# A change to a kernel

A Trainium2 kernel in raw Bass. Each change is traced through the code before it is run; then its result is given, and at the end why.

## The inputs

From the reference program:

~~~python
D_MODEL = 1024
BATCH = 1
SEQ = 2048
DEPTH = 1
CHUNK = 64
Q_BLOCK = 128
EPS = 1e-6
NEG_INF = -1e30
ATT_HEADS = 8
ATT_KV_HEADS = 2
ATT_HEAD_DIM = 64
ATT_Q_WIDTH = ATT_HEADS * ATT_HEAD_DIM
ATT_KV_WIDTH = ATT_KV_HEADS * ATT_HEAD_DIM
IDX_HEADS = 8
IDX_DIM = 32
TOPK_MAX = 256
ROPE_THETA = 500000.0
ROPE_FRACTION = 4
MLSTM_HEADS = 4
MLSTM_HEAD_DIM = 128
MLSTM_WIDTH = MLSTM_HEADS * MLSTM_HEAD_DIM
CONV_WIDTH = 4
N_GROUPS = 4
EXPERTS_PER_GROUP = 8
N_EXPERTS = N_GROUPS * EXPERTS_PER_GROUP
TOP_K_EXPERTS = 2
D_EXPERT = 512
MOE_BLOCK = 128
SPLIT_SIZES = (ATT_Q_WIDTH, ATT_KV_WIDTH, ATT_KV_WIDTH,
               IDX_HEADS * IDX_DIM, IDX_DIM, IDX_HEADS,
               MLSTM_WIDTH, MLSTM_WIDTH, MLSTM_WIDTH, MLSTM_WIDTH,
               MLSTM_HEADS, MLSTM_HEADS,
               D_MODEL, D_MODEL)
D_IN_PROJ = sum(SPLIT_SIZES)
kernel_name = 'hybrid_dsa_mlstm_hmoe_block'
~~~

The reference program's inputs, by name, type and shape:

~~~text
x: float32 [1, 2048, 1024]
positions: int32 [1, 2048]
g_norm_mix: float32 [1, 1024]
w_in: float32 [1, 1024, 5168]
g_q_att: float32 [1, 64]
g_k_att: float32 [1, 64]
w_conv_mlstm: float32 [1, 4, 1024]
b_conv_mlstm: float32 [1, 1024]
b_igate: float32 [1, 4]
b_fgate: float32 [1, 4]
g_norm_mlstm_out: float32 [1, 512]
w_proj_att: float32 [1, 512, 1024]
w_proj_mlstm: float32 [1, 512, 1024]
w_out: float32 [1, 1024, 1024]
g_norm_moe: float32 [1, 1024]
w_router_group: float32 [1, 1024, 4]
b_router_group: float32 [1, 4]
w_router_expert: float32 [1, 1024, 32]
b_router_expert: float32 [1, 32]
w_exp_gate: float32 [1, 32, 1024, 512]
w_exp_up: float32 [1, 32, 1024, 512]
w_exp_down: float32 [1, 32, 512, 1024]
~~~

## The kernel

This version passes the check below. Parts that the changes do not touch are left out, as marked.

~~~python
import math
from contextlib import ExitStack
import concourse.bass as bass
from concourse import mybir
import numpy as np
F32 = mybir.dt.float32
F32R = mybir.dt.float32r
BF16 = mybir.dt.bfloat16
I32 = mybir.dt.int32
U32 = mybir.dt.uint32
ALU = mybir.AluOpType
ACT = mybir.ActivationFunctionType
AX = mybir.AxisListType
P = 128
SEQ, DM = 2048, 1024
NT = SEQ // P
KT = DM // P
# ... lines 18 to 21 left out
AH, AKV, AD = 8, 2, 64
IH, ID = 8, 32
TOPK = 256
CONV = 4
MH, MD = 4, 128
NG, EG, DE = 4, 8, 512
NE = NG * EG
# ... lines 29 to 36 left out
NBLK = 63
# ... lines 38 to 43 left out
        self.eng, self.sem, self.done, self.at, self.k = eng, sem, 0, 0, 0
# ... lines 45 to 70 left out
        def sem(name):
            held.append(nc.alloc_semaphore(prefix + name))
            if name in first:
                nc.gpsimd.sem_inc(held[-1], START)
            return held[-1]
# ... lines 76 to 81 left out
def hold(eng, held):
    eng.sem_inc(held, 1)
def identity(nc, pool, tile, sem):
    nc.gpsimd.memset(tile, 0.0).then_inc(sem, 1)
    pool.wait_ge(sem, 1)
    nc.gpsimd.affine_select(out=tile, in_=tile, compare_op=ALU.not_equal, fill=1.0, base=0,
# ... lines 88 to 94 stand in the diff
    NR, W, NGRP = NG + NE, 512, SEQ // 512
    TILES = W // P
    ORDER = [4, 5, 6, 7, 0, 1, 2, 3]
    LASTM = NGRP * KT - 1
    with ExitStack() as c:
# ... lines 100 to 143 stand in the diff
                    sp.wait_ge(s_ok, u - 1)
                sp.dma_start(gt[:, b, :, :], pg.d["projT"][C_GA:C_GA + 2 * DM, g * W:(g + 1) * W].rearrange("(z r) n -> r z n", z=2)[m * P:(m + 1) * P]
                             ).then_inc(g_in[b], 16)
# ... lines 147 to 197 stand in the diff
                for t in range(TILES * g, TILES * (g + 1)):
                    if t + 2 < NT:
# ... lines 200 to 206 stand in the diff
            nc.gpsimd.memset(eps[:, :], EPS).then_inc(setup, 1)
# ... lines 208 to 214 stand in the diff
                pool.dma_start(x1_d[rows, :], X[:, b, :]).then_inc(st1[b], 16)
                pool.wait_ge(xn_ok, t + 1)
                pool.dma_start(xn_d[rows, :], XN[:, b, :]).then_inc(stn[b], 16)
# ... lines 218 to 221 left out
        def _(act):
            def proj_weights(u):
                b = u % 2
                act.wait_ge(p_in[b], 32 * (u // 2 + 1))
                if u >= 2:
                    act.wait_ge(mm, u - 1)
                nc.scalar.copy(p_hi[:, b, :, :], PR[:, b, :, :]).then_inc(ph, 1)
            def rows(g, at):
                for x in at:
                    k = ORDER[x]
                    if k < 4:
                        act.wait_ge(n_ok, 4 * g + k + 1)
                    else:
                        act.wait_ge(y_in[k], 16 * (g + 1))
                    if g:
                        act.wait_ge(mm, KT * g)
                    nc.scalar.copy(y_hi[:, k, :], REC[:, k, :] if k < 4 else YR[:, k - 4, :]).then_inc(yh, 1)
            def merged(u):
                g, m = divmod(u, KT)
                act.wait_ge(s_ok, u + 1)
                if g:
                    act.wait_ge(out_ps, TILES * g)
                nc.scalar.copy(m_hi[:, m, :], MR[:, u % 2, :]).then_inc(mh, 1)
            def transposed(t):
                for z in range(2):
# ... lines 247 to 252 stand in the diff
                act.wait_ge(x1_ok, t + 1)
                if t:
                    act.wait_ge(sq_ok, t)
                if t >= 2:
                    act.wait_ge(rs_ok, t - 1)
                nc.scalar.activation(SQ[:, :], X[:, b, :], ACT.Square, accum_out=ss[:, b:b + 1]).then_inc(sq_ok, 1)
                act.wait_ge(sq_ok, t + 1)
                nc.scalar.activation(rt[:, b:b + 1], ss[:, b:b + 1], ACT.Sqrt, bias=eps[:, :], scale=1.0 / DM).then_inc(rt_ok, 1)
# ... lines 261 to 263 left out
            for g in range(NGRP):
                for m in range(KT):
                    u = g * KT + m
                    if u < LASTM:
                        proj_weights(u + 1)
                    act.wait_ge(g_in[u % 2], 16 * (u // 2 + 1))
                    nc.scalar.activation(gt[:, u % 2, :, :], gt[:, u % 2, :, :], ACT.Tanh, scale=0.5).then_inc(tg_ok, 1)
                    if m:
# ... lines 272 to 278 stand in the diff
                    if g + 1 < NGRP:
# ... lines 280 to 287 stand in the diff
            def proj_weights(u):
                b = u % 2
                dve.wait_ge(ph, u + 1)
                if u >= 2:
                    dve.wait_ge(mm, u - 1)
                v.tensor_tensor(p_lo[:, b, :, :], PR[:, b, :, :], p_hi[:, b, :, :].bitcast(F32), ALU.subtract).then_inc(pl, 1)
            def normed(g):
                dve.wait_ge(rec_in, 32 * (g + 1))
# ... lines 296 to 298 left out
            def rows(g, at):
                for x in at:
                    k = ORDER[x]
                    dve.wait_ge(yh, 8 * g + x + 1)
                    raw = REC[:, k, :] if k < 4 else YR[:, k - 4, :]
                    if g:
                        dve.wait_ge(mm, KT * g)
                    v.tensor_tensor(y_lo[:, k, :], raw, y_hi[:, k, :].bitcast(F32), ALU.subtract).then_inc(yl, 1)
# ... lines 307 to 318 left out
            def merged(u):
                g, m = divmod(u, KT)
                dve.wait_ge(mh, u + 1)
                if g:
                    dve.wait_ge(out_ps, TILES * g)
# ... lines 324 to 330 stand in the diff
                dve.wait_ge(x_in[b], 16 * (t // 2 + 1))
                v.scalar_tensor_tensor(out=X[:, b, :], in0=po[:, :], scalar=0.5, in1=X[:, b, :], op0=ALU.mult, op1=ALU.add).then_inc(x1_ok, 1)
                dve.wait_ge(rt_ok, t + 1)
                v.reciprocal(rs[:, b:b + 1], rt[:, b:b + 1]).then_inc(rs_ok, 1)
# ... lines 335 to 341 stand in the diff
            rows(0, range(0, 4))
            normed(0)
# ... lines 344 to 349 stand in the diff
                    if u < LASTM:
                        proj_weights(u + 1)
                    if m:
# ... lines 353 to 363 stand in the diff
                        if x == 2:
                            normed(g + 1)
                        rows(g + 1, range(2 * x, 2 * x + 2))
# ... lines 367 to 371 left out
        def _(pe):
            def merge(u):
                g, b = u // KT, u % 2
                pe.wait_ge(pl, u + 1)
                if u >= 2:
                    pe.wait_ge(a_ok, u - 1)
                for x, k in enumerate(ORDER):
                    if u % KT == 0:
                        pe.wait_ge(yl, 8 * g + x + 1)
                    for r, (w, y) in enumerate(((p_hi, y_hi), (p_hi, y_lo), (p_lo, y_hi))):
                        last = nc.tensor.matmul(pm[:, b, k // 4, :], w[:, b, k, :], y[:, k, :], start=(k % 4 == 0 and r == 0), stop=(k % 4 == 3 and r == 2))
# ... lines 383 to 393 stand in the diff
                if t:
                    pe.wait_ge(lg_ok, t)
                for k in range(KT):
                    last = nc.tensor.matmul(pr[:, 0:NR], XT[:, k, :], WR[:, k, :], start=(k == 0), stop=(k == KT - 1))
                last.then_inc(lg_ps, 1)
            def product(t):
# ... lines 400 to 417 left out
                if t:
                    router(t - 1)
            pe.wait_ge(setup, 2)
            for g in range(NGRP):
# ... lines 422 to 434 stand in the diff
    NU = KT + KH
# ... lines 436 to 450 stand in the diff
        psX = c.enter_context(nc.psum_tensor("e_pX", [P, KT, P], F32))
        psG = c.enter_context(nc.psum_tensor("e_pG", [P, 2, DE], F32))
        psH = c.enter_context(nc.psum_tensor("e_pH", [P, KH, P], F32))
        psY = c.enter_context(nc.psum_tensor("e_pY", [P, DM], F32))
# ... lines 455 to 468 left out
        OB = OB.rearrange("p (t e) -> p t e", e=NE)
        assert at <= ROOM * DM
        gm, gs, m1, m2, mt, df, xp, dn = (sb(n, [P, NT, 1]) for n in ("gm", "gs", "m1", "m2", "mt", "df", "exp_df", "dn"))
        nb, be, bs, le, ef = sb("nb", [P, NE]), sb("blocks_end", [P, NE]), sb("bs", [P, 1, NE]), sb("le", [P, NE]), sb("ef", [P, 1])
        SLf, BLf, ROWf = (sb(n, [P, 2 * NT, 1]) for n in ("slf", "blf", "rowf"))
# ... lines 474 to 481 stand in the diff
        (r_set, own, ex_in, ex_ok, cnt_in, cnt_ps, ef_in, ef_ps, be_ok, hot_ok, blk_ok, row_ok, tab_ps, tab_ok) = (sem("r_" + n) for n in (
            "set", "own", "ex_in", "ex_ok", "cnt_in", "cnt_ps", "ef_in", "ef_ps", "be_ok", "hot_ok", "blk_ok", "row_ok", "tab_ps", "tab_ok"))
# ... lines 484 to 486 left out
        (setup, gh, gl, dh, dl, xt_ps, xh_ok, xl_ok, gu_ps, sg_ok, h_ok, ht_ps, hh_ok, hl_ok, y_ps, ya_ok, yv_ok) = (
            sem(n) for n in ("setup", "gate_up_hi", "gate_up_lo", "down_hi", "down_lo", "xt_ps", "xh_ok", "xl_ok", "gu_ps", "sg_ok", "h_ok", "ht_ps",
                             "hh_ok", "hl_ok", "y_ps", "ya_ok", "yv_ok"))
        ix_ok = sem("ix_ok")
        x_in, y_st = pg.sw_sem("e_x_in"), pg.sw_sem("e_y_st", primed=True)
        block = c.enter_context(nc.Block())
        wg, wu, wd = i["w_exp_gate"], i["w_exp_up"], i["w_exp_down"]
# ... lines 494 to 498 left out
        def _(sp):
            def load_gate_up(e, cond, last=None):
                for u in range(KT):
# ... lines 502 to 504 left out
                    sp.dma_start(raw[:, u, 0:DE], wg[bass.ds(e, 1), u * P:(u + 1) * P, :].rearrange("o p n -> (o p) n"), **cond).then_inc(w_in[u], 16)
                    sp.dma_start(raw[:, u, DE:2 * DE], wu[bass.ds(e, 1), u * P:(u + 1) * P, :].rearrange("o p n -> (o p) n"), **cond).then_inc(w_in[u], 16)
            def load_down(e, cond, last=None):
                for k in range(KH):
# ... lines 509 to 515 stand in the diff
            sp.wait_ge(t4_ok, 1)
            sp.dma_start(gate_d.rearrange("(t p) c -> p t c", p=P), T4[:, :, :]).then_inc(t4_st, 16)
# ... lines 518 to 534 left out
        def _(pool):
# ... lines 536 to 570 left out
            def targets(n, b):
                g.tensor_copy(to[:, b:b + 1], TO[:, bass.ds(n, 1)]).then_inc(to_ok, 1)
            def add_rows(n, b):
                pool.wait_ge(to_ok, n + 1)
                hold(pool, held)
# ... lines 576 to 582 stand in the diff
            indices(1, 1)
# ... lines 584 to 629 left out
        def _(pe):
# ... lines 631 to 694 left out
        def _(act):
# ... lines 696 to 705 left out
            def rows(n):
                act.wait_ge(xt_ps, n + 1)
                act.wait_ge(gu_ps, n * KT)
                nc.scalar.copy(x_hi[:, :, :], psX[:, :, :]).then_inc(xh_ok, 1)
            def gate_up_weights(n, lo, hi, first=False):
                for u in range(lo, hi):
# ... lines 712 to 714 left out
                    nc.scalar.copy(w_hi[:, u, :], raw[:, u, :]).then_inc(gh, 1)
            def gate(n):
                act.wait_ge(gu_ps, n * KT + KT)
                act.wait_ge(h_ok, n)
                nc.scalar.activation(SG[:, :], psG[:, 0, :], ACT.Silu).then_inc(sg_ok, 1)
            def down_operands(n):
                act.wait_ge(ht_ps, n + 1)
                act.wait_ge(y_ps, n + START)
# ... lines 723 to 729 stand in the diff
                nc.scalar.copy(Y[:, 0:512], psY[:, 0:512]).then_inc(ya_ok, 1)
            act.wait_ge(xt_ps, 1)
            nc.scalar.copy(x_hi[:, :, :], psX[:, :, :]).then_inc(xh_ok, 1)
# ... lines 733 to 753 left out
        def _(dve):
# ... lines 755 to 819 left out
            for k in range(2):
                part = slice(k * NT, (k + 1) * NT)
# ... lines 822 to 840 left out
            def rows(n):
                dve.wait_ge(xh_ok, n + 1)
                nc.vector.tensor_tensor(x_lo[:, :, :], psX[:, :, :], x_hi[:, :, :].bitcast(F32), ALU.subtract).then_inc(xl_ok, 1)
            def gate_up_weights(n, lo, hi):
                for u in range(lo, hi):
                    dve.wait_ge(gh, n * KT + (u + 1))
                    nc.vector.tensor_tensor(w_lo[:, u, :], raw[:, u, :], w_hi[:, u, :].bitcast(F32), ALU.subtract).then_inc(gl, 1)
            def hidden(n, b):
# ... lines 849 to 851 left out
                nc.vector.scalar_tensor_tensor(out=H[:, :], in0=psG[:, 1, :], scalar=GT[:, b, :], in1=SG[:, :], op0=ALU.mult, op1=ALU.mult).then_inc(h_ok, 1)
            def down_operands(n):
                dve.wait_ge(hh_ok, n + 1)
# ... lines 855 to 861 stand in the diff
                nc.vector.tensor_copy(Y[:, 512:], psY[:, 512:]).then_inc(yv_ok, 1)
            rows(0)
# ... lines 864 to 883 left out
def layout(a):
    out = {n: np.ascontiguousarray(v[0]) for n, v in a.items()}
    out["positions"] = np.ascontiguousarray(out["positions"].reshape(NT, P).T)
    out["b_igate"] = np.repeat(out["b_igate"], NT).reshape(MH * NT, 1)
# ... lines 888 to 893 stand in the diff
         ((0, 4), (2, 5), (3, 6), (1, 7)),
         ((0, 8), (2, 9), (3, 10), (1, 11)),
         ((0, 12), (2, 13), (3, 14), (1, 15)))
ORDER = (6, 7, 8, 4, 0, 1, 2, 3, 5, 9)
HEAD = len(ORDER)
# ... lines 899 to 902 left out
IDX, KEY, ROPED, PLAIN = 8, 12, 32, 36
# ... lines 904 to 911 left out
        sem = pg.semaphores(c)
        w_v = i["w_in"].rearrange("(k p) n -> p k n", p=P)
        head_operands(pg, c, sem, h_hi, h_lo, w_v, w_raw, w_hi, w_lo)
def head_operands(pg, c, sem, h_hi, h_lo, w_v, w_raw, w_hi, w_lo):
    nc, i = pg.nc, pg.i
    sb = lambda n, s, d=F32: c.enter_context(nc.sbuf_tensor("a_" + n, s, d))
    TAB, CE = sb("tables", [P, 4, SEQ]), sb("expanded", [P, 2, 4, P])
    X, T1, T2, SQ = sb("x", [P, 3, 512]), sb("t1", [P, 2, 512]), sb("t2", [P, 512]), sb("sq", [P, 3, 512])
    HI, LO = sb("hi", [P, 2, 512], F32R), sb("lo", [P, 2, 512], F32R)
# ... lines 921 to 928 left out
    (loads, setup, sin_arg, sin_ok, ce_ok, wh_ok, wl_ok, unit_ok, x_ok, ev_ok, t1_ok, rot_ok, t2_ok, aux_ps, aux_ok, y_ok, hi_ok, lo_ok, own_v, own_p) = (
        sem("a_" + n) for n in ("loads", "setup", "sin_arg", "sin_ok", "expanded_ok", "w_hi_ok", "w_lo_ok", "unit_ok", "x_ok", "unit_out_ok", "t1_ok",
                                "rot_ok", "t2_ok", "aux_ps", "aux_ok", "y_ok", "hi_ok", "lo_ok", "own_v", "own_p"))
# ... lines 932 to 936 left out
    ss, rt, rs = (IWs[:, 4 * z:4 * z + 4, :].rearrange("p t h -> p (t h)") for z in range(3))
    XT = 8
    x_t = TAB[:, :, :].rearrange("p a (b n) -> p (a b) n", n=DM)
    h_t = [SQ[:, 0:2, :].rearrange("p a n -> p (a n)"), HI[:, :, :].rearrange("p a n -> p (a n)").bitcast(F32)]
    gain = LO[:, :, :].rearrange("p a n -> p (a n)").bitcast(F32)
    junk = rot[:, :, :].rearrange("p a n -> p (a n)")
    w_in, consts, ident_ok, eps_ok, table_ok = (sem(n) for n in ("w_in", "p1_consts", "p1_ident", "p1_eps", "p1_table"))
# ... lines 944 to 956 left out
    def _(sp):
# ... lines 958 to 961 left out
        def store(u):
# ... lines 963 to 969 left out
            for s, part in enumerate((HI, LO)):
# ... lines 971 to 978 left out
                rows = ID if IDX <= u < KEY else P
# ... lines 980 to 1018 left out
    def _(pool):
# ... lines 1020 to 1042 left out
    def _(pe):
# ... lines 1044 to 1106 left out
    def _(act):
        def weights(m):
            act.wait_ge(w_in, 16 * m + 16)
            if m >= 2:
                act.wait_ge(unit_ok, NCH * (m - 1))
            nc.scalar.copy(w_hi[:, m % 2, :, :], w_raw[:, :, :]).then_inc(wh_ok, 1)
# ... lines 1113 to 1198 left out
    def _(dve):
        v = nc.vector
        own = Steps(dve, own_v)
        def weights(m):
            dve.wait_ge(wh_ok, m + 1)
            v.tensor_tensor(w_lo[:, m % 2, :, :], w_raw[:, :, :], w_hi[:, m % 2, :, :].bitcast(F32), ALU.subtract).then_inc(wl_ok, 1)
# ... lines 1205 to 1271 left out
        A, K, KH, KL = ang[:, :, :], kk[:, :, :], kh[:, :, :], kl[:, :, :]
# ... lines 1273 to 1277 left out
        for part, turn in ((KH, TURN1), (KL, TURN1), (KH, TURN2), (KL, TURN2), (K, TURN3)):
# ... lines 1279 to 1300 left out
SCORE_STEPS = [(n, h, lo, hi) for quad in QUADS for _, n in quad for h in range(IH) for lo, hi in pieces(n)]
# ... lines 1302 to 1329 left out
def tail_and_index(pg, h_hi, h_lo, w_raw, w_hi, w_lo):
# ... lines 1331 to 1333 left out
    with ExitStack() as c:
        sb = lambda n, s, d=F32: c.enter_context(nc.sbuf_tensor("x_" + n, s, d))
        sem = pg.semaphores(c, "x_")
        out_t = sb("out", [P, 2, 512])
        IK, IQ, IW = sb("ik", [P, SEQ], F32R), sb("iq", [P, 2, IH, P], F32R), sb("iw", [P, NT, IH])
        S, R, G = sb("score", [P, 4, SEQ]), sb("relu", [P, 2, 1024]), sb("above", [P, SEQ], BF16)
        BIT, BITF, onei = sb("bits", [P, 33], I32), sb("bits_f", [P, 32]), sb("one_i", [P, 4], I32)
        neg = sb("neg", [P, 1])
        cnt, pos, sg, need, thr, miss, t, ties = (sb(n, [P, 4]) for n in ("count", "is_pos", "sign", "need", "count_thr", "miss", "kth", "ties"))
# ... lines 1343 to 1345 left out
        w_in, loads, setup = (sem(n) for n in ("w_in", "loads", "setup"))
        wh_ok, wl_ok, unit_ok, ev_ok = (sem(n) for n in ("w_hi_ok", "w_lo_ok", "unit_ok", "unit_out_ok"))
        iq_in = [sem(f"iq_in{b}") for b in range(2)]
        stored = [sem(f"unit_stored{b}") for b in range(2)]
# ... lines 1350 to 1356 left out
        MB = [S[:, j, 0:SEQ // 2].bitcast(BF16) for j in range(4)]
# ... lines 1358 to 1418 left out
        def _(pe):
# ... lines 1420 to 1439 left out
            def z(k):
                n, h, lo, hi = SCORE_STEPS[k]
# ... lines 1442 to 1476 left out
        def _(act):
            pace, state = Pace(), [0, 0]
            def weights(m):
                w = cols(m)[1]
                act.wait_ge(w_in, 16 * (m - READY) + 16)
                act.wait_ge(unit_ok, NCH * (m - 1))
                nc.scalar.copy(w_hi[:, m % 2, :, 0:w], w_raw[:, :, 0:w]).then_inc(wh_ok, 1)
# ... lines 1484 to 1497 left out
            def relu(k):
                n, h, lo, hi = SCORE_STEPS[k]
# ... lines 1500 to 1542 left out
        def _(dve):
# ... lines 1544 to 1546 left out
            def weights(m):
                w = cols(m)[1]
                dve.wait_ge(wh_ok, m - READY + 1)
                v.tensor_tensor(w_lo[:, m % 2, :, 0:w], w_raw[:, :, 0:w], w_hi[:, m % 2, :, 0:w].bitcast(F32), ALU.subtract).then_inc(wl_ok, 1)
# ... lines 1551 to 1561 left out
            for g, quad in enumerate(QUADS):
                for j, n in quad:
                    W = width(n)
# ... lines 1565 to 1585 left out
                for j, n in quad:
                    W = width(n)
# ... lines 1588 to 1634 left out
                for j, n in quad:
                    W = width(n)
# ... lines 1637 to 1644 left out
                    own(v.scalar_tensor_tensor(out=eq, in0=CUM[j][:, 0:W], scalar=ties[:, j:j + 1], in1=eq, op0=ALU.is_le, op1=ALU.mult))
                    v.tensor_tensor(SEL[j][:, 0:W], G[:, 0:W], eq, ALU.add).then_inc(m_ok, 1)
                    x += 1
                    dve.wait_ge(m_ok, x)
                    stores[j] += 1
# ... lines 1650 to 1656 stand in the diff
    sum_d, rec_d = pg.dram("exp_sums", (AH, SEQ)), pg.dram("inverse_sums", (AH, SEQ))
    NGRP = SEQ // 512
# ... lines 1659 to 1661 left out
    R4, E1, HALO = AH // AKV, MD + 1, CONV - 1
    KS_SCALE = MD ** -0.5
    AHEAD, RING = 4, 6
    STEPS = [(n, v) for n in range(NT) for v in range(AKV)]
    FIRST = [sum(n + 1 for n, _ in STEPS[:s]) for s in range(len(STEPS) + 1)]
    FLAT = FIRST[-1]
    at_nm, at_st, at = {0: 0}, {}, 1
# ... lines 1669 to 1673 left out
    def parts(n):
        return [(a, min(width(n), a + 512)) for a in range(0, width(n), 512)]
    LOG = [R4 * len(parts(n)) for n, _ in STEPS]
    def due(s, j):
        return LOG[s + AHEAD] * (j + 1) // (STEPS[s][0] + 1) if s + AHEAD < len(STEPS) else 0
    CHUNK0, PERIOD, NKC = 32, 15, 4
    UNITS_AT = [1 + 5 * m // 2 if q == 0 else CHUNK0 + 4 * PERIOD * (q - 1) - 11 + 7 * m for q in range(4) for m in range(2 * MH)]
    def chunk_at(f, off):
        c, r = divmod(f - CHUNK0 - off, PERIOD)
# ... lines 1683 to 1688 stand in the diff
    def sums(d, g):
# ... lines 1690 to 1692 left out
    with ExitStack() as c:
        sb = lambda n, s, d=F32: c.enter_context(nc.sbuf_tensor("t_" + n, s, d))
        sem = pg.semaphores(c, "t_")
# ... lines 1696 to 1704 stand in the diff
        PH, PL = sb("probT_hi", [P, LAG + 1, 512], F32R), sb("probT_lo", [P, LAG - 1, 512], F32R)
# ... lines 1706 to 1713 left out
        B2 = c.enter_context(nc.psum_tensor("t_B2", [P, 2, 512], F32))
        sum_in, rec_ok, rec_st = sem("sum_in"), sem("rec_ok"), sem("rec_st")
        gF, gI, ge, gl, gb, gd, gc, gM = (sb("g_" + n, [RW, P]) for n in ("F", "I", "e", "l", "b", "d", "cm", "M"))
        gW = sb("g_W", [RW, 4, P])
        bi, bf, one = (sb("g_" + n, [RW, 1]) for n in ("bi", "bf", "one"))
# ... lines 1719 to 1725 stand in the diff
        SQ = T2
        VO, CN, N1 = (sb("m_" + n, [P, MH, E1]) for n in ("VO", "CN", "N1"))
        den, rec, ss, ms, rs, sc = (sb("m_" + n, [P, MH]) for n in ("den", "rec", "ss", "ms", "rs", "sc"))
        inv = sb("m_powers", [P, 2, MH])
        SUM = sb("sums", [P, NGRP - 1, 32])
        hv = lambda z: z.rearrange("p (a b) n -> p a b n", b=2)
        wide = B2[:, :, :].rearrange("p a (b n) -> p a b n", b=2)[:, :, :, 0:E1]
        setup, idf_ok, idb_ok, row_ok = (sem(n) for n in ("setup", "idf_ok", "idb_ok", "row_ok"))
# ... lines 1734 to 1737 left out
        y_st = [sem(f"y_stored{b}") for b in range(2)]
        mk_set, l_ok, mx_ok, nm_ok, d_ok, st_ok, p_ok, ph_ok, pl_ok, pv_ok, ou_ok, vh_ok, vl_ok = (sem(n) for n in (
# ... lines 1740 to 1744 left out
        c_st = [sem(f"u_stored{b}") for b in range(3)]
# ... lines 1746 to 1748 left out
        ym_st = [sem(f"m_stored{b}") for b in range(2)]
# ... lines 1750 to 1757 left out
        def units_before(b, j):
            return len([k for k in range(j) if k % 3 == b])
        @block.sync
        def _(sp):
            def load(n):
                src = queries(n)
# ... lines 1764 to 1768 left out
            def load_unit(j):
# ... lines 1770 to 1772 left out
                lo = max(0, q * 512 - HALO)
# ... lines 1774 to 1798 left out
            def load_keys(q):
                part = slice(q * 512, (q + 1) * 512)
# ... lines 1801 to 1817 left out
            def side(f):
# ... lines 1819 to 1867 left out
                k = chunk_at(f, 18)
# ... lines 1869 to 1874 stand in the diff
                for k in range(2):
                    sp.dma_start(y_d[k * AD:(k + 1) * AD, 2 * v:2 * v + 2, n * P:(n + 1) * P],
                                 OU[0:AD, s % 2, k::2, :]).then_inc(y_st[s % 2], 16)
                sp.dma_start(sum_d[v * R4:(v + 1) * R4, n * P:(n + 1) * P].rearrange("(o h) n -> o h n", o=1), OU[AD:AD + 1, s % 2, :, :]
                             ).then_inc(y_st[s % 2], 16)
            for f in range(FLAT + 20):
                s = ended(f, 1)
                if s is not None and STEPS[s][1] == 1 and STEPS[s][0] + 4 < NT:
# ... lines 1883 to 1888 stand in the diff
                    n, v = STEPS[s]
                    if v == 0 and n % 4 == 0 and n:
                        for b in range(2):
                            sp.wait_ge(y_st[b], 48 * len(range(b, s, 2)))
                        sp.dma_start(SUM[:, n // 4 - 1, :], sums(sum_d, n // 4 - 1)).then_inc(sum_in, 16)
                    if v == 0 and n % 4 == 2 and n > 4:
                        sp.wait_ge(rec_ok, n // 4)
# ... lines 1896 to 1903 left out
        def _(pool):
            g = nc.gpsimd
            own, small = Steps(pool, setup), Steps(pool, own_g)
            rows = lambda at: pg.d["projT"][at:at + MH, :].rearrange("h (c n) -> (h c) n", n=P)
# ... lines 1908 to 2004 left out
        def _(pe):
# ... lines 2006 to 2234 left out
        def _(dve):
# ... lines 2236 to 2238 left out
            def maximum(s, x, seen):
# ... lines 2240 to 2246 left out
                lo, hi = parts(n)[p]
# ... lines 2248 to 2378 left out
def build(nc, ins, out):
    pg = Prog(nc, ins)
    pg.out = out
    with ExitStack() as c:
        h_hi = c.enter_context(nc.sbuf_tensor("h_hi", [P, KT, SEQ], F32R))
        h_lo = c.enter_context(nc.sbuf_tensor("h_lo", [P, KT, SEQ], F32R))
        w_raw = c.enter_context(nc.sbuf_tensor("w_raw", [P, KT, P], F32))
        w_hi = c.enter_context(nc.sbuf_tensor("w_hi", [P, 2, KT, P], F32R))
# ... lines 2387 to 2398 stand in the diff
    nc = bacc.Bacc("TRN2", target_bir_lowering=False, num_devices=1, dynamic_dma_scratch_size=8192)
    arrays, ins = {}, {}
    for name, a in layout({n: np.asarray(v) for n, v in inputs.items()}).items():
# ... lines 2402 to 2407 left out
~~~

## The check

Each version is built for the chip and then run in the instruction-level simulator with its race detector on. The run must end, and the outputs must be finite and agree with the reference within bounds. A version can fail by a data race, a semaphore race, a deadlock, NaN or inf, wrong values, a read of memory that it has not written, or a refusal by the build. The simulator fills memory that was never written with NaN and refuses most reads of bytes that still belong to an earlier tile. The race detector takes semaphore waits and drains, with what follows from them, as order. Queue order serves between TensorE's matmuls and transposes, except in the row-tile case below; on another engine it does not order a compute instruction's write after an earlier compute instruction's read, whatever the distance. It also counts as data races, when nothing orders them, two engines on one PSUM bank and 32-partition quadrant, reads included; two matmuls from different row tiles of one tiling mode into one bank and quadrant; and two Pool instructions in which different Q7 cores both read or both write the same 16 partitions, the cores being counted from each operand's start partition. A wait on an engine's compute instruction covers its earlier compute instructions. Most reads of SBUF or PSUM bytes last written under another tensor's name are refused, padding included.

## Change 1, to the kernel above

~~~diff
--- before.py
+++ after.py
@@ -88,7 +88,24 @@
                             pattern=[[-1, P]], channel_multiplier=1).then_inc(sem, 1)
 def rope_freqs():
     return [float(np.float32(np.float64(ROPE_THETA) ** (-2.0 * j / 16))) for j in range(8)]
-def merge_and_output(pg, LG, BI):
+def merge_views(shared):
+    part = [shared[:, z * 2048:(z + 1) * 2048] for z in range(4)]
+    rows = lambda a: a.rearrange("p (k n) -> p k n", k=4)
+    return rows(part[0]), part[1].rearrange("p (b k n) -> p b k n", b=2, k=8), rows(part[2]), part[3].rearrange("p (b n) -> p b n", b=2)
+def proj_weights(eng, pg, shared, u, landed):
+    PR, m, b = merge_views(shared)[1], u % KT, u % 2
+    for k, name in ((4, "w_proj_mlstm"), (0, "w_proj_att")):
+        eng.dma_start(PR[:, b, k:k + 4, :],
+                      pg.i[name].rearrange("(k p) n -> p k n", p=P)[:, :, m * P:(m + 1) * P]).then_inc(landed, 16)
+def group_rows(eng, pg, shared, k, landed):
+    YR, _, _, XN = merge_views(shared)
+    src, Y0 = pg.d["y_attT" if k < 4 else "y_mlT"], XN.rearrange("p s (k n) -> p (s k) n", k=2)
+    eng.dma_start((YR if k >= 4 else Y0)[:, k % 4, :], src[:, k % 4, 0:512]).then_inc(landed, 16)
+def group_inverses(eng, pg, shared, g, landed):
+    REC = merge_views(shared)[2]
+    for z in range(2):
+        eng.dma_start(REC[z * AD:(z + 1) * AD, :, :], pg.d["inverse_sums"][z::2, g * 512:(g + 1) * 512].partition_broadcast(AD)).then_inc(landed, 16)
+def merge_and_output(pg, LG, BI, shared):
     nc, i = pg.nc, pg.i
     x1_d, xn_d = pg.out, pg.dram("xn", (SEQ, DM))
     rec_d = pg.d["inverse_sums"]
@@ -100,44 +117,44 @@
         sb = lambda n, s, d=F32: c.enter_context(nc.sbuf_tensor("o_" + n, s, d))
         sem = pg.semaphores(c, "o_")
         y_hi, y_lo = sb("y_hi", [P, 8, W], F32R), sb("y_lo", [P, 8, W], F32R)
-        YR, REC = sb("y", [P, 4, W]), sb("inverse", [P, 4, W])
-        PR = sb("p", [P, 2, 8, P])
+        YR, PR, REC, XN = merge_views(shared)
         p_hi, p_lo = sb("p_hi", [P, 2, 8, P], F32R), sb("p_lo", [P, 2, 8, P], F32R)
         w_hi, w_lo = sb("w_hi", [P, KT, DM], F32R), sb("w_lo", [P, KT, DM], F32R)
         gt = sb("gate", [P, 2, 2, W])
         m_hi, m_lo = sb("m_hi", [P, KT, W], F32R), sb("m_lo", [P, KT, W], F32R)
         MR = sb("m", [P, 2, W])
-        X, XN, XT, SQ = sb("x", [P, 2, DM]), sb("xn", [P, 2, DM]), sb("xT", [P, KT, P]), sb("sq", [P, DM], BF16)
-        Y0 = XN[:, :, :].rearrange("p a (b n) -> p (a b) n", n=W)
-        G, WR, SUM = sb("gain", [P, DM]), sb("wr", [P, KT, NR]), sb("sums", [P, 32])
+        X, XT, SQ = sb("x", [P, 2, DM]), sb("xT", [P, KT, P]), sb("sq", [P, DM], BF16)
+        WO = sb("wo", [P, DM])
+        out_rows = (WO[:, :], XT[:, :, :].rearrange("p k n -> p (k n)"))
+        Y0 = XN.rearrange("p a (b n) -> p (a b) n", n=W)
+        G, RT, SUM = sb("gain", [P, DM]), sb("router", [P, KT, NR + 1]), sb("sums", [P, 32])
+        WR, GC = RT[:, :, 0:NR], RT[:, :, NR:NR + 1]
         ss, rt, rs = (sb(n, [P, 2]) for n in ("ss", "rt", "rs"))
         eps, IDN = sb("eps", [P, 1]), sb("ident", [P, P])
         pm = c.enter_context(nc.psum_tensor("o_pm", [P, 2, 2, W], F32))
         po = c.enter_context(nc.psum_tensor("o_po", [P, DM], F32))
         pt = c.enter_context(nc.psum_tensor("o_pt", [P, KT // 2, P], F32))
         pr = c.enter_context(nc.psum_tensor("o_pr", [P, 512], F32))
-        y_in = [sem(f"y_in{k}") for k in range(8)]
-        p_in = [sem(f"p_in{b}") for b in range(2)]
+        y_in = [pg.early[f"y{k}"] for k in range(8)]
+        p_in = [pg.early["p"], sem("p_in1")]
+        rec_in, wr_ok = pg.early["inverse"], sem("wr_ok")
         g_in = [sem(f"gate_in{b}") for b in range(2)]
         w_in = [pg.sw_sem(f"o_w_in{k}") for k in range(2)]
         x_in = [sem(f"x_in{b}") for b in range(2)]
         st1 = [pg.sw_sem(f"x1_stored{b}") for b in range(2)]
         stn = [pg.sw_sem(f"xn_stored{b}") for b in range(2)]
-        (consts, setup, sum_in, rec_ok, rec_st, rec_in, n_ok, yh, yl, ph, pl, wh, wl) = (sem(n) for n in (
-            "consts", "setup", "sum_in", "rec_ok", "rec_st", "rec_in", "normed", "y_hi_ok", "y_lo_ok", "p_hi_ok", "p_lo_ok", "w_hi_ok", "w_lo_ok"))
+        (consts, setup, sum_in, rec_ok, rec_st, n_ok, yh, yl, ph, pl, wh, wl) = (sem(n) for n in (
+            "consts", "setup", "sum_in", "rec_ok", "rec_st", "normed", "y_hi_ok", "y_lo_ok", "p_hi_ok", "p_lo_ok", "w_hi_ok", "w_lo_ok"))
         (mm, tg_ok, a_ok, s_ok, mh, ml, out_ps, x1_ok, sq_ok, rt_ok, rs_ok, xn_ok, tr, xt_ok, lg_ps, lg_ok) = (sem(n) for n in (
             "mm", "tanh_ok", "gated_ok", "sum_ok", "m_hi_ok", "m_lo_ok", "out_ps", "x1_ok", "sq_ok", "rt_ok", "rs_ok", "xn_ok", "tr", "xt_ok",
             "lg_ps", "lg_ok"))
         block = c.enter_context(nc.Block())
         @block.sync
         def _(sp):
-            def proj_weights(u):
-                m, b = u % KT, u % 2
+            def weights(u):
                 if u >= 2:
                     sp.wait_ge(pl, u - 1)
-                for k, name in ((4, "w_proj_mlstm"), (0, "w_proj_att")):
-                    sp.dma_start(PR[:, b, k:k + 4, :],
-                                 i[name].rearrange("(k p) n -> p k n", p=P)[:, :, m * P:(m + 1) * P]).then_inc(p_in[b], 16)
+                proj_weights(sp, pg, shared, u, p_in[u % 2])
             def gates(u):
                 g, m, b = u // KT, u % KT, u % 2
                 if u >= 2:
@@ -147,51 +164,44 @@
             def rows(g, ks, first=0):
                 for x in range(first, len(ks)):
                     k = ks[x]
-                    if x >= 4 and g:
+                    if x >= 4:
                         sp.wait_ge(yl, 8 * g + x - 3)
-                    elif g:
+                    else:
                         sp.wait_ge(n_ok, 4 * g)
                     src = pg.d["y_attT" if k < 4 else "y_mlT"]
-                    sp.dma_start((YR if g or k >= 4 else Y0)[:, k % 4, :], src[:, k % 4, g * W:(g + 1) * W]).then_inc(y_in[k], 16)
+                    sp.dma_start(YR[:, k % 4, :], src[:, k % 4, g * W:(g + 1) * W]).then_inc(y_in[k], 16)
             def inverses(g):
-                if g:
-                    sp.wait_ge(yl, 8 * g)
+                sp.wait_ge(yl, 8 * g)
                 if g == NGRP - 1:
                     sp.wait_ge(rec_st, 16)
-                for z in range(2):
-                    sp.dma_start(REC[z * AD:(z + 1) * AD, :, :], rec_d[z::2, g * W:(g + 1) * W].partition_broadcast(AD)).then_inc(rec_in, 16)
+                group_inverses(sp, pg, shared, g, rec_in)
             def residual(t):
                 if t >= 2:
                     sp.wait_ge(st1[t % 2], 16 * (t // 2))
                     sp.wait_ge(xn_ok, t - 1)
+                    sp.wait_ge(tr, 2 * (t - 1))
                 sp.dma_start(X[:, t % 2, :], i["x"][t * P:(t + 1) * P, :]).then_inc(x_in[t % 2], 16)
             last = lambda d: d[:, (NGRP - 1) * W:].rearrange("h (a b) -> h a b", b=32)
-            proj_weights(0)
-            rows(0, ORDER[:4])
-            inverses(0)
-            rows(0, ORDER, 4)
             gates(0)
-            proj_weights(1)
+            weights(1)
             gates(1)
             sp.dma_start(SUM[:, :], last(pg.d["exp_sums"])).then_inc(sum_in, 16)
             for g in range(NGRP):
                 for m in range(KT):
                     u = g * KT + m
                     if u + 2 <= LASTM:
-                        proj_weights(u + 2)
+                        weights(u + 2)
                         gates(u + 2)
-                    if u == 1:
+                    if u == 2:
                         sp.dma_start(G[:, :], i["g_norm_moe"].partition_broadcast(P)).then_inc(consts, 16)
-                        sp.dma_start(WR[:, :, 0:NG], i["w_router_group"].rearrange("(k p) n -> p k n", p=P)).then_inc(consts, 16)
-                        sp.dma_start(WR[:, :, NG:NR], i["w_router_expert"].rearrange("(k p) n -> p k n", p=P)).then_inc(consts, 16)
-                        sp.dma_start(BI[:, 0, 0:NG], i["b_router_group"].partition_broadcast(P)).then_inc(consts, 16)
-                        sp.dma_start(BI[:, 0, NG:NR], i["b_router_expert"].partition_broadcast(P)).then_inc(consts, 16)
+                        sp.dma_start(RT[:, :, :], i["router"]).then_inc(consts, 16)
+                        sp.dma_start(BI[:, 0, :], i["router_bias"]).then_inc(consts, 16)
+                    if u == 4:
+                        for t in range(2):
+                            residual(t)
                 if g == 0:
                     sp.wait_ge(rec_ok, 1)
                     sp.dma_start(last(rec_d), SUM[:, :]).then_inc(rec_st, 16)
-                    sp.wait_ge(wl, KT)
-                    for t in range(2):
-                        residual(t)
                 if g + 1 < NGRP:
                     rows(g + 1, ORDER[:4])
                     inverses(g + 1)
@@ -200,7 +210,7 @@
                         residual(t + 2)
                     if g + 1 < NGRP and t == TILES * g:
                         rows(g + 1, ORDER, 4)
-            sp.wait_ge(consts, 80)
+            sp.wait_ge(consts, 48)
         @block.gpsimd
         def _(pool):
             identity(nc, pool, IDN[:, :], setup)
@@ -208,7 +218,7 @@
             for k in range(KT):
                 if k >= 2:
                     pool.wait_ge(wl, k - 1)
-                pool.dma_start(X[:, k % 2, :], i["w_out"][k * P:(k + 1) * P, :]).then_inc(w_in[k % 2], 16)
+                pool.dma_start(out_rows[k % 2], i["w_out"][k * P:(k + 1) * P, :]).then_inc(w_in[k % 2], 16)
             for t in range(NT):
                 rows, b = slice(t * P, (t + 1) * P), t % 2
                 pool.wait_ge(x1_ok, t + 1)
@@ -247,6 +257,8 @@
                     act.wait_ge(tr, 2 * t + z + 1)
                     if t:
                         act.wait_ge(lg_ps, t)
+                    else:
+                        act.wait_ge(wl, KT)
                     nc.scalar.copy(XT[:, 4 * z:4 * z + 4, :], pt[:, :, :]).then_inc(xt_ok, 1)
             def squares(t):
                 b = t % 2
@@ -272,7 +284,7 @@
                         merged(u - 1)
                     if g == 0:
                         act.wait_ge(w_in[m % 2], 16 * (m // 2 + 1))
-                        nc.scalar.copy(w_hi[:, m, :], X[:, m % 2, :]).then_inc(wh, 1)
+                        nc.scalar.copy(w_hi[:, m, :], out_rows[m % 2]).then_inc(wh, 1)
                 merged(g * KT + KT - 1)
                 for x in range(TILES):
                     t = TILES * g + x
@@ -280,8 +292,9 @@
                         rows(g + 1, range(2 * x, 2 * x + 2))
                     if t:
                         transposed(t - 1)
+                    if t == NT - 1:
+                        transposed(t)
                     squares(t)
-            transposed(NT - 1)
         @block.vector
         def _(dve):
             v = nc.vector
@@ -324,7 +337,8 @@
                 v.tensor_tensor(m_lo[:, m, :], MR[:, u % 2, :], m_hi[:, m, :].bitcast(F32), ALU.subtract).then_inc(ml, 1)
             def logits(t):
                 dve.wait_ge(lg_ps, t + 1)
-                v.tensor_copy(LG[:, t, :], pr[:, 0:NR]).then_inc(lg_ok, 1)
+                dve.wait_ge(rs_ok, t + 1)
+                v.tensor_scalar(LG[:, t, :], pr[:, 0:NR], rs[:, t % 2:t % 2 + 1], None, ALU.mult).then_inc(lg_ok, 1)
             def output(t):
                 b = t % 2
                 dve.wait_ge(out_ps, t + 1)
@@ -335,7 +349,6 @@
                 dve.wait_ge(rs_ok, t + 1)
                 if t >= 2:
                     dve.wait_ge(stn[b], 16 * (t // 2))
-                    dve.wait_ge(tr, 2 * (t - 1))
                 v.scalar_tensor_tensor(out=XN[:, b, :], in0=X[:, b, :], scalar=rs[:, b:b + 1], in1=G[:, :],
                                        op0=ALU.mult, op1=ALU.mult).then_inc(xn_ok, 1)
             proj_weights(0)
@@ -344,6 +357,9 @@
             rows(0, range(4, 8))
             dve.wait_ge(sum_in, 16)
             v.reciprocal(SUM[:, :], SUM[:, :]).then_inc(rec_ok, 1)
+            def router_weights():
+                dve.wait_ge(consts, 48)
+                v.tensor_tensor(WR, WR, GC.broadcast_to([P, KT, NR]), ALU.mult).then_inc(wr_ok, 1)
             for g in range(NGRP):
                 for m in range(KT):
                     u = g * KT + m
@@ -353,11 +369,11 @@
                         merged(u - 1)
                     if g == 0:
                         dve.wait_ge(wh, m + 1)
-                        v.tensor_tensor(w_lo[:, m, :], X[:, m % 2, :], w_hi[:, m, :].bitcast(F32), ALU.subtract).then_inc(wl, 1)
+                        v.tensor_tensor(w_lo[:, m, :], out_rows[m % 2], w_hi[:, m, :].bitcast(F32), ALU.subtract).then_inc(wl, 1)
                     gated(u)
                 merged(g * KT + KT - 1)
                 if g == 0:
-                    dve.wait_ge(consts, 80)
+                    router_weights()
                 for x in range(TILES):
                     t = TILES * g + x
                     if g + 1 < NGRP:
@@ -383,11 +399,11 @@
                 last.then_inc(mm, 1)
             def transposes(t, z):
                 if z == 0:
-                    pe.wait_ge(xn_ok, t + 1)
+                    pe.wait_ge(x1_ok, t + 1)
                 if 2 * t + z:
                     pe.wait_ge(xt_ok, 2 * t + z)
                 for k in range(4):
-                    last = nc.tensor.transpose(pt[:, k, :], XN[:, t % 2, (4 * z + k) * P:(4 * z + k + 1) * P], IDN[:, :])
+                    last = nc.tensor.transpose(pt[:, k, :], X[:, t % 2, (4 * z + k) * P:(4 * z + k + 1) * P], IDN[:, :])
                 last.then_inc(tr, 1)
             def router(t):
                 pe.wait_ge(xt_ok, 2 * t + 2)
@@ -422,13 +438,13 @@
                 for m in range(KT):
                     merge(g * KT + m)
                 if g == 0:
-                    pe.wait_ge(consts, 80)
+                    pe.wait_ge(wr_ok, 1)
                 for x in range(TILES):
                     product(TILES * g + x)
             transposes(NT - 1, 0)
             transposes(NT - 1, 1)
             router(NT - 1)
-def route_and_experts(pg, LG, BI):
+def route_and_experts(pg, LG, BI, shared):
     nc, i = pg.nc, pg.i
     gate_d = pg.dram("gates_of_tokens", (SEQ, 4))
     NR, KH, ROOM = NG + NE, DE // P, 6
@@ -436,15 +452,16 @@
     with ExitStack() as c:
         sb = lambda n, s, d=F32: c.enter_context(nc.sbuf_tensor("e_" + n, s, d))
         sem = pg.semaphores(c, "e_", "y_ps ya_ok yv_ok")
-        raw = sb("raw", [P, NU, 1024])
+        raw, raw_down = sb("raw", [P, KT, 1024]), shared[:, 4096:8192].rearrange("p (k n) -> p k n", k=KH)
         w_hi, w_lo = sb("w_hi", [P, NU, 1024], F32R), sb("w_lo", [P, NU, 1024], F32R)
-        XG, Y, work = sb("xg", [P, 2, DM]), sb("y", [P, DM]), sb("work", [P, ROOM, DM])
+        XG, Y = shared[:, 0:2 * DM].rearrange("p (b n) -> p b n", b=2), shared[:, 2 * DM:3 * DM]
+        work = sb("work", [P, ROOM, DM])
         IX, IXF, ix = sb("ix", [P, NBLK + 2], I32), sb("ix_f", [P, NBLK]), sb("ix_now", [P, 2], I32)
         TO, TOF, to, pad = sb("to", [P, NBLK], I32), sb("to_f", [P, NBLK]), sb("to_now", [P, 3], I32), sb("pad", [P, 1])
         T4, GR = sb("gate_table", [P, NT, 4]), sb("gate_rows", [P, 2, 4])
         HIT, GT, SLOT = sb("hit", [P, 2, 2]), sb("gate_now", [P, 2, 1]), sb("slot_now", [P, 2, 1])
         x_hi, x_lo = sb("x_hi", [P, KT, P], F32R), sb("x_lo", [P, KT, P], F32R)
-        SG, H = sb("sg", [P, DE]), sb("h", [P, DE])
+        SG, H = (shared[:, 3 * DM + z * DE:3 * DM + (z + 1) * DE] for z in range(2))
         h_hi, h_lo = sb("h_hi", [P, KH, P], F32R), sb("h_lo", [P, KH, P], F32R)
         BE = sb("be", [1, LAST + 1], I32)
         IDN = sb("ident", [P, P])
@@ -474,8 +491,8 @@
         w4i, w8i, ti, pi, ci = sb("w4i", [P, 1, NG], I32), sb("w8i", [P, 1, EG], I32), sb("ti", [P, 2, NT], I32), sb("pi", [P, 1], I32), sb("ci", [P, P], I32)
         pf1 = sb("pf1", [P, 1])
         w4, w8, tf, pf, cf = sb("w4", [P, 1, NG]), sb("w8", [P, 1, EG]), sb("tf", [P, 2 * NT, 1]), sb("pf", [P, 1]), sb("cf", [P, 1, P])
-        in_row = raw[:, KT:KT + 2, :].rearrange("p a b -> p (a b)").bitcast(BF16).rearrange("p (s r) -> p s r", r=P)
-        in_blk = raw[:, KT + 2:KT + 4, :].rearrange("p a b -> p (a b)").bitcast(BF16)[:, 0:2 * NT * 2 * NBLK].rearrange("p (s z b) -> p s z b", z=2, b=NBLK)
+        in_row = raw_down[:, 0:2, :].rearrange("p a b -> p (a b)").bitcast(BF16).rearrange("p (s r) -> p s r", r=P)
+        in_blk = raw_down[:, 2:4, :].rearrange("p a b -> p (a b)").bitcast(BF16)[:, 0:2 * NT * 2 * NBLK].rearrange("p (s z b) -> p s z b", z=2, b=NBLK)
         hot = XG[:, 0, :].bitcast(BF16)[:, 0:2 * NT * NBLK].rearrange("p (s b) -> p s b", b=NBLK)
         w_in = [sem(f"w{u}") for u in range(NU)]
         held = sem("held")
@@ -509,7 +526,7 @@
                     if last is not None:
                         sp.wait_ge(dl, last * KH + (k + 1))
                         hold(sp, held)
-                    sp.dma_start(raw[:, KT + k, :], wd[bass.ds(e, 1), k * P:(k + 1) * P, :].rearrange("o p n -> (o p) n"), **cond).then_inc(w_in[KT + k], 16)
+                    sp.dma_start(raw_down[:, k, :], wd[bass.ds(e, 1), k * P:(k + 1) * P, :].rearrange("o p n -> (o p) n"), **cond).then_inc(w_in[KT + k], 16)
             def expert(n):
                 return sp.value_load(BE[0:1, bass.ds(n, 1)], min_val=0, max_val=NE - 1)
             load_gate_up(0, {})
@@ -576,7 +593,7 @@
                 pool.wait_ge(ya_ok, n + 1 + START)
                 pool.wait_ge(yv_ok, n + 1 + START)
                 hold(pool, held)
-                pool.indirect_dma_start(pg.out, bass.IndirectOffsetOnAxis(to[:, b:b + 1].bitcast(U32), 0), Y[:, :], None, compute_op=ALU.add).then_inc(y_st, 16)
+                pool.indirect_dma_start(pg.out, bass.IndirectOffsetOnAxis(to[:, b:b + 1].bitcast(U32), 0), Y, None, compute_op=ALU.add).then_inc(y_st, 16)
             pool.wait_ge(tab_ok, 1)
             indices(0, 0)
             gather(0, 0)
@@ -723,7 +740,7 @@
                 nc.scalar.copy(h_hi[:, :, :], psH[:, :, :]).then_inc(hh_ok, 1)
                 for k in range(KH):
                     act.wait_ge(w_in[KT + k], 16 * n + 16)
-                    nc.scalar.copy(w_hi[:, KT + k, :], raw[:, KT + k, :]).then_inc(dh, 1)
+                    nc.scalar.copy(w_hi[:, KT + k, :], raw_down[:, k, :]).then_inc(dh, 1)
             def result(n):
                 act.wait_ge(y_ps, n + 1 + START)
                 act.wait_ge(y_st, 16 * n + PRIMED)
@@ -855,7 +872,7 @@
                 nc.vector.tensor_tensor(h_lo[:, :, :], psH[:, :, :], h_hi[:, :, :].bitcast(F32), ALU.subtract).then_inc(hl_ok, 1)
                 for k in range(KH):
                     dve.wait_ge(dh, n * KH + (k + 1))
-                    nc.vector.tensor_tensor(w_lo[:, KT + k, :], raw[:, KT + k, :], w_hi[:, KT + k, :].bitcast(F32), ALU.subtract).then_inc(dl, 1)
+                    nc.vector.tensor_tensor(w_lo[:, KT + k, :], raw_down[:, k, :], w_hi[:, KT + k, :].bitcast(F32), ALU.subtract).then_inc(dl, 1)
             def result(n):
                 dve.wait_ge(y_ps, n + 1 + START)
                 dve.wait_ge(y_st, 16 * n + PRIMED)
@@ -888,6 +905,11 @@
     out["b_fgate"] = np.repeat(out["b_fgate"], NT).reshape(MH * NT, 1)
     out["w_conv_mlstm"] = np.ascontiguousarray(out["w_conv_mlstm"].reshape(CONV, 2 * MH, P).transpose(2, 0, 1))
     out["b_conv_mlstm"] = np.ascontiguousarray(out["b_conv_mlstm"].reshape(2 * MH, P).T)
+    per_row = lambda w: w.reshape(KT, P, -1).transpose(1, 0, 2)
+    parts = (out.pop("w_router_group"), out.pop("w_router_expert"), out["g_norm_moe"])
+    out["router"] = np.ascontiguousarray(np.concatenate([per_row(w) for w in parts], axis=2))
+    bias = np.concatenate([out.pop("b_router_group"), out.pop("b_router_expert")])
+    out["router_bias"] = np.ascontiguousarray(np.broadcast_to(bias, (P, NG + NE)))
     return out
 ROUNDS = 31
 QUADS = (((0, 3), (2, 2)),
@@ -1650,7 +1672,7 @@
                     pace.mark(n)
                     project(pace.due())
             project(UNITS * KT + 100)
-def attend_and_recur(pg):
+def attend_and_recur(pg, shared):
     nc, i = pg.nc, pg.i
     y_d, ym_d = pg.dram("y_attT", (P, AH // 2, SEQ)), pg.dram("y_mlT", (P, MH, SEQ))
     qk_d = pg.dram("qkT", (2 * MH, P, SEQ))
@@ -1683,6 +1705,7 @@
         return c if r == 0 and 0 <= c < NT else None
     def unit_at(f, off):
         return UNITS_AT.index(f - off) if f - off in UNITS_AT else None
+    FIRST_STEP = {n: s for s, (n, v) in enumerate(STEPS) if v == 0}
     LAG = 4
     V_AT = (3, 28, 60)
     SPLIT_AT = (8, 40, 80)
@@ -1696,9 +1719,10 @@
         idb, mxp = sb("ident_b", [P, P], BF16), sb("max_part", [P, 2, R4, 4])
         KS, K2 = sb("k", [P, AKV, SEQ], F32R), sb("k_shift", [P, AKV, SEQ], F32R)
         Q, Q2 = sb("q", [P, 4, AH, P], F32R), sb("q_shift", [P, 4, AH, P], F32R)
-        MB = sb("mask", [P, 4, SEQ], BF16)
+        MB = shared[:, 0:4096].bitcast(BF16).rearrange("p (s n) -> p s n", s=4)
         X, MN, WI = sb("m_X", [P, 2, 4, MH, P]), sb("m_MN", [P, 2, MH, P]), sb("m_WI", [P, 2, MH, P])
-        CY, YM, GN = sb("v_Y", [P, 3, 512]), sb("m_Y", [P, 2, MH, P]), sb("m_gain", [P, MH, MD])
+        units = [shared[:, lo:lo + n * w].rearrange("p (b w) -> p b w", b=n) for lo, n, w in ((4096, 3, 512), (5632, 2, 512), (6656, 3, HALO + 512))]
+        CY, YM, GN = units[0], sb("m_Y", [P, 2, MH, P]), sb("m_gain", [P, MH, MD])
         OU, DEC = sb("out", [AD + 1, 2, R4, P]), sb("m_DEC", [P, MH, NT])
         VR = sb("v", [P, 4, AKV, AD])
         VH, VL = sb("v_hi", [P, NT, AKV, AD + 1], F32R), sb("v_lo", [P, NT, AKV, AD], F32R)
@@ -1719,7 +1743,7 @@
         ends, car, gx, gdec = sb("g_ends", [RW, 2]), sb("g_car", [RW, 2]), sb("g_x", [RW, 1]), sb("g_dec", [RW, 1])
         E4, C4, C2 = sb("g_E4", [MH, NT, 2]), sb("g_C4", [MH, NT + 1]), sb("g_C2", [MH, NT, 2])
         COL = sb("g_cols", [P, 4, MH, NT])
-        U, TH = sb("v_U", [P, 3, HALO + 512]), sb("v_T", [P, 2, 512])
+        U, TH = units[2], units[1]
         wt, bt = sb("v_w", [P, CONV, 2 * MH]), sb("v_b", [P, 2 * MH])
         CAUS = sb("m_caus", [P, P])
         QW, AR, MP, KW, T1, T2 = (sb("m_" + n, [P, MH, P]) for n in ("QW", "AR", "PT", "KW", "T1", "T2"))
@@ -1869,6 +1893,19 @@
                 if k is not None:
                     sp.wait_ge(ym_ok, k + 1)
                     sp.dma_start(ym_d[:, :, k * P:(k + 1) * P], YM[:, k % 2, :, :]).then_inc(ym_st[k % 2], 16)
+            def merge_operands():
+                for b in range(2):
+                    sp.wait_ge(ym_st[b], 32)
+                    sp.wait_ge(y_st[b], 48 * len(range(b, FIRST_STEP[4], 2)))
+                for b in range(3):
+                    sp.wait_ge(c_st[b], 16 * units_before(b, len(UNITS_AT)))
+                sp.wait_ge(rec_st, 16)
+                proj_weights(sp, pg, shared, 0, pg.early["p"])
+                for k in range(4):
+                    group_rows(sp, pg, shared, 4 + k, pg.early[f"y{4 + k}"])
+                group_inverses(sp, pg, shared, 0, pg.early["inverse"])
+                for k in range(4):
+                    group_rows(sp, pg, shared, k, pg.early[f"y{k}"])
             def store(s):
                 n, v = STEPS[s]
                 sp.wait_ge(ou_ok, s + 1)
@@ -1883,6 +1920,9 @@
                     n = STEPS[s][0]
                     sp.wait_ge(st_ok, at_st[s, n] + 1)
                     load(n + 4)
+                if s is not None and STEPS[s] == (NT - 2, 1):
+                    sp.wait_ge(st_ok, at_st[s, NT - 2] + 1)
+                    merge_operands()
                 s = ended(f, LAG)
                 if s is not None:
                     store(s)
@@ -2387,12 +2427,14 @@
         w_lo = c.enter_context(nc.sbuf_tensor("w_lo", [P, 2, KT, P], F32R))
         project_head(pg, h_hi, h_lo, w_raw, w_hi, w_lo)
         tail_and_index(pg, h_hi, h_lo, w_raw, w_hi, w_lo)
-    attend_and_recur(pg)
     with ExitStack() as c:
+        shared = c.enter_context(nc.sbuf_tensor("shared", [P, 2 * 4096 + 16], F32))
+        pg.early = {n: nc.alloc_semaphore("early_" + n) for n in ("p", "inverse", *(f"y{k}" for k in range(8)))}
+        attend_and_recur(pg, shared)
         LG, BI = c.enter_context(nc.sbuf_tensor("logits", [P, NT, NG + NE], F32)), c.enter_context(nc.sbuf_tensor("router_bias", [P, 1, NG + NE], F32))
-        c.enter_context(nc.sbuf_tensor("to_512_bytes", [P, 120], F32))
-        merge_and_output(pg, LG, BI)
-        route_and_experts(pg, LG, BI)
+        c.enter_context(nc.sbuf_tensor("to_512_bytes", [P, 104], F32))
+        merge_and_output(pg, LG, BI, shared)
+        route_and_experts(pg, LG, BI, shared)
 def kernel(**inputs):
     import concourse.bacc as bacc
     from concourse.bass_utils import run_bass_kernel_spmd
~~~

### Trace

1. Hunks in order. Helpers: `merge_views` cuts `shared` (8208 F32 per row) into YR 0:2048, PR 2048:4096, REC 4096:6144, XN 6144:8192. `proj_weights`, `group_rows` and `group_inverses` issue loads on a given engine.
 - Merge: those four buffers become views. WO is new, `out_rows` is WO and XT, RT holds router weights plus a gain column. y_in, p_in[0] and rec_in come from `pg.early`, and wr_ok is new. SP drops the group-0 loads. residual(0) and residual(1) move to u==4, residual waits on tr, and consts is 48.
 - ACT: transposed(0) waits wl, and transposed(NT-1) moves before squares. DVE: logits scale by rs, router_weights is added, a tr wait is dropped. PE: transposes read X and the wr_ok wait is new.
 - Route: raw_down, XG, Y, SG and H become views.
 - layout: `router` and `router_bias`.
 - Attend: MB, CY, TH and U become views. `merge_operands` is issued after step (14,1). build: `shared`, `pg.early`, pad 104.

2. Do the attend views overlap? MB 0:4096 has four slots of 1024 F32; CY 4096:5632, TH 5632:6656, U 6656:8201. They are disjoint and inside 8208. Everything is one tensor, so the name rule is not touched.

3. Which bytes do the early loads overwrite? YR 0:2048 is MB slots 0 and 1 (n=12, 13). PR with b=0 is 2048:3072, slot 2 (n=14). Slot 3 (n=15, still in use) begins at 3072, and `proj_weights(sp, pg, shared, 0, ...)` stays below it. The wait `st_ok, at_st[s, NT - 2] + 1` has the form that guards `load(n + 4)` and covers slot 2 and, through earlier work on that engine, slots 0 and 1. REC covers CY and TH slot 0; Y0 covers TH slot 1 and U. All 32 unit stores are awaited by `c_st[b], 16 * units_before(b, 32)`: 11, 11 and 10 stores. A unit's store follows its computation, so TH and U are finished too, as far as the printed lines show.

4. Can those waits hang SP? The last unit is at 32 + 120 - 11 + 49 = 190. Step 29 is (14,1), FIRST[29] = 225, with 15 tiles, so `ended(f,1)` falls about f=240. Chunks 12 to 15 begin at 212 and need the units of q=3, so their stores are issued well before. ym_st needs chunks 0 to 3, two per buffer, value 32; those stores are issued at f=50 to 95. y_st needs steps 0 to 7: FIRST_STEP[4] = 8, four per buffer, 192. No hang.

5. Are those semaphore values unambiguous? The ym and y stores reuse two buffers, and the buffer must be stored before it is rewritten, so increments beyond 32 or 192 should follow the earlier completions; the deciding compute lines are left out. The c_st values are final totals.

6. Is `sp.wait_ge(rec_st, 16)` unambiguous? The inverse stores are issued under `if v == 0 and n % 4 == 2 and n > 4`, after `sp.wait_ge(rec_ok, n // 4)`: n=6 (group 0), n=10 (group 1), n=14 (group 2). The last is step 28, whose tiles end at f=224, so with LAG 4 it is issued about f=228, before merge_operands at about 240. Three stores can be in flight on one semaphore, 16 each. Does anything order store 2 after store 1's completion? rec_ok 2 comes from DVE's second reciprocal, which follows the second SUM load; that load is issued after y_st waits. SUM has NGRP-1 = 3 separate columns of 32, so no buffer reuse forces a wait on rec_st. No printed line waits on rec_st before this one. The lines just after the rec_ok wait, 1896 to 1903, are left out; the store stands there, and a wait before it is not seen.

7. What follows? The Trainium skill's DMA page says that two DMAs in flight sharing one semaphore can pass a wait before the first has fully landed, and that issue order on one engine is not completion order. So 16 can be met by increments of stores 2 and 3 as well as by store 1's. `group_inverses(..., 0, ...)` then reads columns 0:512 of inverse_sums, exactly what store 1 writes. A wait that any one of three unordered increments can meet is a semaphore race. Formerly the inverse load stood in the next block, so this mid-block wait is new.

8. Remaining places. out_rows: XT receives odd w_out rows; `act.wait_ge(wl, KT)` precedes transposed(0)'s write, and DVE's reads are done by then. Pool's reuse of a row waits `wl, k - 1`.

9. X reuse: residual(t) overwrites what transposes(t-2) read; `tr, 2 * (t - 1)` is 2(t-2)+2, exactly that. For t=2 it is 2, from transposes(0), which needs only x1_ok 1 and the PT buffer. The later `rows(g + 1, ORDER, 4)` now stands behind that wait, but the first four row loads were issued before it and serve x=0 and 1, so DVE can reach output(0). No cycle is seen.

10. rs: logits(t) waits `rs_ok, t + 1`. The reciprocal of t+2 overwrites the slot; it waits rt_ok t+3, which follows ACT's wait on x1_ok t+3, a DVE instruction after logits(t). Ordered through ACT. The scaling is right: (x·rs·g)W = rs·(x(gW)).

11. ACT's end: transposed(15) needs tr 31 and 32 and lg_ps 15. PE supplies them from x1_ok 16 and router(14), which needs logits(13). squares(15) comes after, and DVE's output(15) waits for it only after x1. No cycle.

12. Router weights: consts gets three loads, 48, waited in full; RT is [128,8,37], matching `router`. wr_ok is waited for by PE. The in-place product reads GC, column 36, outside WR.

13. Space in merge: 178 KiB of large buffers (182272) plus 1184 + 128 + 24 + 4 + 512 is 184124; outer 32832 + 2304 + 144 + 416 = 35696; total 219820 against 229376 - 8192 = 221184. It fits. Route exchanges 32768 moved bytes for 32832 and a pad smaller by 64, so it is equal. Attend grows by 28 bytes.

14. Route views: XG 0:2048, Y 2048:3072, SG and H 3072:4096, raw_down 4096:8192, disjoint; earlier users belong to the previous block.

15. Weighing: every other moved access closes on a printed wait or on the buffer discipline. The rec_st wait at 16, with three stores that nothing printed orders, stays open and is met first, at the wait itself. The forecast is a semaphore race, with the reservation that left-out lines could order the stores.

Verdict before the run: it fails with a semaphore race (chance of passing: 33 in 100).

### Result

The version failed with a semaphore race.

~~~text
SemaphoreRace: SP (I-11634) waits for semaphore $116 t_rec_st >= 16, which can be met by SP (I-11269) (incremented it to 16) and also by SP (I-11610) (incremented it to 48): on hardware the wait may pass after either.
~~~

## Trying a fix

Steps 6 and 7 found it: `t_rec_st` is `rec_st`, the wait for 16 is in `merge_operands`, I-11269 is likely group 0's store and I-11610, reaching 48, group 2's. Only the total of all three stores, 16 * (NGRP - 1), names one state.

~~~diff
--- before.py
+++ after.py
@@ -1900,5 +1900,5 @@
                 for b in range(3):
                     sp.wait_ge(c_st[b], 16 * units_before(b, len(UNITS_AT)))
-                sp.wait_ge(rec_st, 16)
+                sp.wait_ge(rec_st, 16 * (NGRP - 1))
                 proj_weights(sp, pg, shared, 0, pg.early["p"])
                 for k in range(4):
~~~

The three stores are issued by about f=228 and `merge_operands` comes about f=240, so 48 is reachable and only all three completions meet it; group 0's inverses have then landed. No space or semaphore is added. The `ym_st` and `y_st` waits below their final totals rest on buffer reuse in left-out lines. The remaining risk is a hidden race on a moved buffer or in the merge block, which this run never reached. Chance of passing: 77 in 100.

The patched version deadlocked.

~~~text
DeadlockException: Deadlock detected!
simulate(): machine quiescent with 5 timeline(s) still parked — deadlock:
  Core 0: DVE waits for ACT, ACT waits for SP, SP waits for PE, PE waits for DVE.
  The program has branches, so an instruction said to be still to come may never run.
  Core 0: DVE is stuck at I-22221 (EventSemaphore, just before kernel.py:306): o_p_hi_ok (Sem134) is 10 and must be >= 11. ACT I-21618 (TensorCopy, kernel.py:238) would add 1, but comes 1 instruction after I-21617, where ACT is stuck; 21 more instructions would add to it.
  Core 0: ACT is stuck at I-21617 (EventSemaphore, just before kernel.py:238): early_p (Sem100) is 160 and must be >= 192. SP I-21177 (DMACopy, kernel.py:98) would add 16, but comes 1 instruction after I-21175, where SP is stuck; 21 more instructions would add to it.
[cut]
~~~

### A second try, on top of the first

The first fault is gone; another one that it hid now shows, in the merge block. `early_p` stands at 160 after weights 0, 2, 4, 6 and 8; ACT needs 192 for u=10, and DVE needs `o_p_hi_ok` 11, ACT's copy for it. SP issues `weights(10)` only after group 0's last `residual(5)`, whose new line `sp.wait_ge(tr, 2 * (t - 1))` asks for 8, the end of `transposes(3)`. Those likely stand in `product(4)`, behind merges 8 to 15, whose operands need `weights(10)`. Step 9 checked only `residual(2)`. The `tr` wait protects X, so it must stay. Residual 4g+1 has to be issued after group g's weights: shifting the tile range back by one does that at every group boundary, 5, 9 and 13 alike.

~~~diff
--- before.py
+++ after.py
@@ -206,5 +206,5 @@
                     rows(g + 1, ORDER[:4])
                     inverses(g + 1)
-                for t in range(TILES * g, TILES * (g + 1)):
+                for t in range(max(0, TILES * g - 1), TILES * (g + 1) - 1):
                     if t + 2 < NT:
                         residual(t + 2)
~~~

SP issues residuals 2 to 4, then 5 to 8, 9 to 12 and 13 to 15, each once. `residual(5)` now follows `weights(17)` and the first row loads of group 2, so `product(4)` can run; `residual(6)` needs `transposes(4)`, likely in `product(5)`, before the later rows. `t == TILES * g` still occurs in each group. No count or space changes. The left-out lines of `product` and a fault in the expert block, not yet reached, remain risks. Chance of passing: 77 in 100.

The patched version passed the check.

The run confirms both patches together; the patched version was not run on a chip. The total of 48 cures the race, and the shifted range breaks the cycle while keeping the `tr` wait. Given up: early issue of residuals 5, 9 and 13, and the issue of any load of `merge_operands` before stores 2 and 3 land. The second try guessed `product(4)`; printed ACT lines suffice, since `transposed(3)` follows group 1's `m` loop. No other place needs mending.

## Why change 1 failed

A wait that increments can meet in different ways is a semaphore race unless the uncounted ones are ordered after the wait or after those it counts. The DMA page gives the chip's side: DMAs in flight on one semaphore can fill each other's count, and issue order on a queue is not completion order. If the first store had not landed, stale inverses would be read, but the stores lie many steps apart and stale data there is unlikely. Before the change, the group-0 inverses were loaded in the merge block, after the attend block had ended.

The second rule: a wait in an in-order stream holds back everything issued later on it, so nothing that the wait needs may depend on those later loads. Here `transposes(3, 1)` waits for `xt_ok` 7, and `transposed(3)` stands behind ACT's `m` loop of group 1. Before the change, `residual(5)` waited only for `st1` and `xn_ok`, which group 0 supplies by itself.

The trace in hindsight. The forecast was right, by the right cause. Steps 6 and 7 decided it. Step 6 rested on left-out lines for the store itself; the message bears out its increments.

Step 9 is false on the printed lines: it followed only t = 2 and missed the cycle at the last tile of group 0. The first run reported only the semaphore race; with that cured, the next run showed the deadlock.

Step 5 closed the partial `ym_st` 32 and `y_st` 192 on left-out compute lines. The patched version keeps both values and passes, so the result bears that step out: later stores into a reused buffer come after the increments that these waits count. The `rec_st` stores have no such reuse.

To carry over. When a wait on a DMA semaphore is moved or added in the middle of a stream, count every store issued before it on that semaphore; a threshold below their total can be met by the wrong store's increments unless waits order those stores. When a wait is added to a load, follow it also at the last tile of each group, where what it waits for may stand behind later loads of the same engine.
